# A change to a kernel

A Trainium2 kernel in raw Bass. Each change is traced through the code before it is run; then its result is given, and at the end why.

## The inputs

From the reference program:

~~~python
D_MODEL = 2048
BATCH = 1
SEQ = 1024
DEPTH = 1
MIX_WIDTH = D_MODEL
LRU_WIDTH = MIX_WIDTH // 2
LRU_BLOCKS = 8
LRU_BLOCK_DIM = LRU_WIDTH // LRU_BLOCKS
CONV_WIDTH = 4
LRU_C = 8.0
ATT_WIDTH = MIX_WIDTH - LRU_WIDTH
ATT_HEADS = 8
HEAD_DIM = ATT_WIDTH // ATT_HEADS
KV_LATENT = 256
IDX_HEADS = 16
IDX_DIM = 64
INDEX_TOPK = 256
Q_BLOCK = 128
REL_BUCKETS = 32
REL_MAX_DIST = 128
EPS = 1e-6
IN_SIZES = (
    LRU_WIDTH,
    LRU_WIDTH,
    ATT_HEADS * HEAD_DIM,
    KV_LATENT,
    ATT_WIDTH,
    IDX_HEADS * IDX_DIM,
    IDX_DIM,
    IDX_HEADS,
)
IN_COLS = sum(IN_SIZES)
IN_SPLITS = tuple(int(v) for v in np.cumsum(IN_SIZES)[:-1])
kernel_name = "hymba_rglru_dsa_hybrid"
_drawn_inputs = setup_inputs
def setup_inputs(seed: int = 0) -> dict:
    key = jax.random.key(seed)
    ks = jax.random.split(key, 20)
    f32 = jnp.float32
    nrm = lambda k, shape, scale: jax.random.normal(k, shape, f32) * scale
    a0 = jax.random.uniform(ks[9], (DEPTH, LRU_WIDTH), f32, 0.9, 0.999)
    s0 = a0 ** (1.0 / LRU_C)
    lam = jnp.log(s0) - jnp.log1p(-s0)
    return {
        "x": nrm(ks[0], (BATCH, SEQ, D_MODEL), 1.0),
        "norm_g": 1.0 + nrm(ks[1], (DEPTH, D_MODEL), 0.02),
        "w_in": nrm(ks[2], (DEPTH, D_MODEL, IN_COLS), D_MODEL ** -0.5),
        "conv_w": nrm(ks[3], (DEPTH, CONV_WIDTH, LRU_WIDTH), CONV_WIDTH ** -0.5),
        "conv_b": nrm(ks[4], (DEPTH, LRU_WIDTH), 0.01),
        "lru_wa": nrm(ks[5], (DEPTH, LRU_BLOCKS, LRU_BLOCK_DIM, LRU_BLOCK_DIM), LRU_BLOCK_DIM ** -0.5),
        "lru_ba": nrm(ks[6], (DEPTH, LRU_WIDTH), 0.01),
        "lru_wx": nrm(ks[7], (DEPTH, LRU_BLOCKS, LRU_BLOCK_DIM, LRU_BLOCK_DIM), LRU_BLOCK_DIM ** -0.5),
        "lru_bx": nrm(ks[8], (DEPTH, LRU_WIDTH), 0.01),
        "lru_lambda": lam,
        "ckv_norm_g": 1.0 + nrm(ks[10], (DEPTH, KV_LATENT), 0.02),
        "idx_k_norm_g": 1.0 + nrm(ks[11], (DEPTH, IDX_DIM), 0.02),
        "idx_k_norm_b": nrm(ks[12], (DEPTH, IDX_DIM), 0.01),
        "w_uk": nrm(ks[13], (DEPTH, ATT_HEADS, HEAD_DIM, KV_LATENT), HEAD_DIM ** -0.5),
        "w_uv": nrm(ks[14], (DEPTH, ATT_HEADS, KV_LATENT, HEAD_DIM), KV_LATENT ** -0.5),
        "w_out": nrm(ks[15], (DEPTH, MIX_WIDTH, D_MODEL), MIX_WIDTH ** -0.5),
        "rel_bias": nrm(ks[16], (REL_BUCKETS, ATT_HEADS), 0.5),
        "final_norm_g": 1.0 + nrm(ks[17], (D_MODEL,), 0.02),
    }
def setup_inputs(seed=0):
    import zlib
    import numpy as np
    out = dict(_drawn_inputs(seed))
    spreads = {}
    factors = {'norm_g': 4.841,
     'conv_b': 10.77,
     'lru_ba': 64.0,
     'lru_bx': 64.0,
     'ckv_norm_g': 8.0,
     'idx_k_norm_g': 8.0,
     'idx_k_norm_b': 8.0,
     'final_norm_g': 8.002}
    for name, (base, spread) in spreads.items():
        noise = np.random.default_rng([zlib.crc32(name.encode()), seed]).standard_normal(out[name].shape)
        drawn = base * np.exp(spread * noise) if base else spread * noise
        out[name] = __import__('jax').numpy.asarray(drawn.astype(out[name].dtype))
    for name, factor in factors.items():
        out[name] = (out[name] * factor).astype(out[name].dtype)
    return out
~~~

## The kernel

This version passes the check below. Parts that the changes do not touch are left out, as marked.

~~~python
import math
from contextlib import ExitStack
import concourse.bass as bass
from concourse import mybir
F32 = mybir.dt.float32
F32R = mybir.dt.float32r
BF16 = mybir.dt.bfloat16
ALU = mybir.AluOpType
ACT = mybir.ActivationFunctionType
AX = mybir.AxisListType
ds = bass.ds
P = 128
D = 2048
S = 1024
KT = D // P
QB = S // P
LRU = 1024
G = LRU // P
CONV = 4
NH = 8
HD = 128
C = 256
CT = C // P
IH = 16
ID = 64
TOPK = 256
BUCKETS = 32
MAX_DIST = 128
EPS = 1e-6
NT = 512
COL_XA, COL_GA, COL_Q, COL_CKV, COL_GB, COL_QI, COL_KI = 0, 1024, 2048, 3072, 3328, 4352, 5376
KW = ID + IH
PIECES = 4
PK = KT // PIECES
T_KW, T_C, T_QI, T_LRU, T_ATT = 0, 1, 3, 11, 27
TILES = 43
PARS = (CONV + 4) * G + CT + 2
XB = 4
AHEAD = 3
FIRST_SCORED = TOPK // P
UNITS = 2 * (QB - FIRST_SCORED)
SKIP = FIRST_SCORED * P
IXN = (S - SKIP) // 2
ALL_TOKENS = [(0, 0, NT), (NT, NT, NT)]
IX_TOKENS = [(0, SKIP, IXN), (NT, SKIP + IXN, IXN)]
FULL = sum((q + 1) * P for q in range(QB))
OFF = [P * q * (q + 1) // 2 for q in range(QB)]
SCORED = FULL - OFF[FIRST_SCORED]
NEG = -3.0e38
TAKEN = -3.38e38
BIG = 1.0e30
ROUNDS = TOPK // 8
BR = 3 * P
COPIES = P // NH
OC = 512
OCH = D // OC
OPK = 2
OP = KT // OPK
HALF_T = 4
CHUNKS = 2 * OCH
def off(q):
    return OFF[q] - OFF[FIRST_SCORED]
class Tally:
    def __init__(self, sem):
        self.sem, self.base, self.n = sem, 0, 0
    def did(self, ins):
        ins.then_inc(self.sem, 1)
        self.n += 1
        return self.base + self.n
    def now(self):
        return self.base + self.n
    def enter(self, i, per):
        self.start, self.per = self.base + self.n, per
        self.base, self.n = self.start + i * per, 0
    def leave(self, count):
        assert self.n == self.per, (self.n, self.per)
        self.base, self.n = self.start + count * self.per, 0
def layer(nc, a, out):
    x, w_in, w_out = a["x"][0], a["w_in"][0], a["w_out"][0]
    yl_d = nc.dram_tensor("y_lru_dram", [G, P, S], F32).ap()
    q_d = nc.dram_tensor("q_dram", [NH, P, S], F32).ap()
    gate_d = nc.dram_tensor("gate_dram", [NH, P, S], F32).ap()
    c_d = nc.dram_tensor("c_dram", [CT, P, S], F32).ap()
    wk_d = nc.dram_tensor("wuk_dram", [NH, P, CT, HD], F32).ap()
    bias_h = nc.dram_tensor("bias_rows", [NH, P * BR], F32)
    bias_d = bias_h.ap()
    ctx = ExitStack()
    with ctx:
        def sem(name):
            return ctx.enter_context(nc.semaphore(name))
        def alloc(stack):
            return lambda name, shape, dt=F32: stack.enter_context(nc.sbuf_tensor(name, shape, dt))
        sb = alloc(ctx)
        hT_hi = sb("hT_hi", [P, KT, S], F32R)
        hT_lo = sb("hT_lo", [P, KT, S], F32R)
        ident = sb("ident", [P, P])
        causal = sb("causal", [P, P])
        par_t = sb("par_t", [P, PARS])
        conv_w = par_t[:, 0:CONV * G].rearrange("p (j g) -> p j g", g=G)
        lru_p = par_t[:, CONV * G:(CONV + 4) * G].rearrange("p (k g) -> p k g", g=G)
        c_g = par_t[:, PARS - 4:PARS - 2]
        k_gb = par_t[0:ID, PARS - 2:PARS]
        decay = sb("decay", [P, 2, G])
        sp_t = sb("sp_t", [P, 5, G])
        eps = sb("eps", [P, 1])
        pause = sb("pause", [P, 1])
        stat = sb("stat", [P, 3 * XB])
        w_nat = sb("w_nat", [P, QB, IH])
        g_col = sb("g_col", [P, KT])
        sums = sb("sums", [P, QB, 3])
        sb("line_pad", [P, 8])
        ph = ExitStack()
        sbp = alloc(ph)
        w_raw = sbp("w_raw", [P, PIECES, PK, P])
        w_hi = sbp("w_hi", [P, PIECES, PK, P], F32R)
        w_lo = sbp("w_lo", [P, PIECES, PK, P], F32R)
        p0 = ExitStack()
        s0 = alloc(p0)
        xin = s0("xin", [P, XB, D])
        kw_hi = s0("kw_hi", [P, KT, KW], F32R)
        kw_lo = s0("kw_lo", [P, KT, KW], F32R)
        junk = s0("junk", [P, D], BF16)
        par_rows = s0("par_rows", [PARS, P])
        g_rows = s0("g_rows", [KT, P])
        onehot = s0("onehot", [BUCKETS, BR])
        rel = s0("rel", [BUCKETS, NH])
        rel_wide = s0("rel_wide", [BUCKETS, NH, COPIES])
        bias_sb = s0("bias_sb", [NH * COPIES, BR])
        p0.close()
        scores = sbp("scores", [P, SCORED])
        pb = ExitStack()
        sB = alloc(pb)
        ki_hi = sB("ki_hi", [P, S], F32R)
        ki_lo = sB("ki_lo", [P, S], F32R)
        pa = ExitStack()
        sA = alloc(pa)
        kw_sb = sA("kw_sb", [KW, S])
        k_t = sA("k_t", [ID, S])
        c_sb = sA("c_sb", [P, CT, S])
        c_sq = sA("c_sq", [P, CT, S])
        c_rs = sA("c_rs", [P, S])
        ones_k = sA("ones_k", [ID, ID])
        ones_c = sA("ones_c", [P, P])
        pa.close()
        stack_a1 = sB("stack_a1", [P, S], F32R)
        stack_b1 = sB("stack_b1", [P, S], F32R)
# ... lines 147 to 149 left out
        stack_a, stack_b = [stack_a0, stack_a1], [stack_b0, stack_b1]
        pb.close()
        pc = ExitStack()
        sC = alloc(pc)
        rg = sC("rg", [P, S])
        pu = ExitStack()
        xc_lo = alloc(pu)("xc_lo", [P, S], F32R)
        pu.close()
        av = sC("av", [P, S])
        ig = sC("ig", [P, S])
        pu = ExitStack()
        sU = alloc(pu)
        wuk = sU("wuk", [P, NH, C])
        wuk_t0 = sU("wuk_t0", [P, NH * CT // 2, HD])
        pu.close()
        pu = ExitStack()
        wuk_t1 = alloc(pu)("wuk_t1", [P, NH * CT // 2, HD])
        pu.close()
        wuk_t = [wuk_t0, wuk_t1]
        xc = sC("xc", [P, S])
        pu = ExitStack()
        xc_hi = alloc(pu)("xc_hi", [P, S], F32R)
        pu.close()
        th = sC("th", [P, S])
        sg = sC("sg", [P, S])
        w_gates = sC("w_gates", [P, 2, P])
        mask_at = 4 * (3 * PIECES * PK * P + SCORED + 6 * S + 2 * P)
        mask = sC("mask", [P, FULL], BF16)
        top8 = sC("top8", [P, QB, 8])
        wg_hi = sC("wg_hi", [P, 2, P], F32R)
        wg_lo = sC("wg_lo", [P, 2, P], F32R)
        pc.close()
        ph.close()
        ph = ExitStack()
        s3 = alloc(ph)
        c_t = s3("c_t", [P, CT, S])
        kT = [s3(f"kT{i}", [P, S]) for i in range(2)]
        vN = [s3(f"vN{i}", [P, QB, HD]) for i in range(2)]
        prob_sb = s3("prob_sb", [P, (8 + 7 + 6) * P])
        pT0 = s3("pT0", [P, 6, 2 * P])
        pT1 = s3("pT1", [P, 8, 2 * P])
        qT1 = s3("qT1", [P, S])
        qT0 = s3("qT0", [P, S])
        qT = [qT0, qT1]
        gate = s3("gate", [P, 2, 2 * P])
        wk = s3("wk", [P, CT, HD])
        wk_lo = s3("wk_lo", [P, CT, HD], F32R)
        wv = [s3(f"wv{i}", [P, CT, HD]) for i in range(2)]
        tb = [s3(f"tb{i}", [P, 2 * P]) for i in range(2)]
        yf = s3("yf", [P, 2 * P])
        before = 4 * (CT * S + 6 * S + 21 * P + 14 * 2 * P + 4 * P + 4 * CT * HD + 4 * P + 2 * P)
        assert before == mask_at
        s3("mask_kept", [P, FULL], BF16)
        yl_raw = s3("yl_raw", [P, NT])
        wk_hi = s3("wk_hi", [P, CT, HD], F32R)
        pT = [pT0, pT1]
        ph.close()
        ph = ExitStack()
        s4 = alloc(ph)
        wo_raw = s4("wo_raw", [P, 4, OPK, OC])
        gf_bc = s4("gf_bc", [P, D])
        wo_lo = s4("wo_lo", [P, 2, OPK, OC], F32R)
        res01 = s4("res01", [P, 2, D])
        s4("wo_pad", [P, P])
        wo_hi = s4("wo_hi", [P, 2, OPK, OC], F32R)
        res23 = s4("res23", [P, 2, D])
        res = [res01[:, 0, :], res01[:, 1, :], res23[:, 0, :], res23[:, 1, :]]
        junk4 = s4("junk4", [P, OC], BF16)
        ssq = s4("ssq", [P, HALF_T, OCH])
        fstat = s4("fstat", [P, 3, HALF_T])
        ph.close()
        latent = slice(G - CT, G)
        c_hi, c_lo = hT_hi[:, latent, :], hT_lo[:, latent, :]
        PS = [ctx.enter_context(nc.psum_tensor(f"ps{i}", [P, S], F32)) for i in range(4)]
        PJ, X = PS[0:2], PS[2:4]
        PROB_AT = [15 * P, 16 * P, 18 * P, 8 * P, 0, 15 * P, 8 * P, 0]
        prob = [prob_sb[:, PROB_AT[q]:PROB_AT[q] + (q + 1) * P] for q in range(QB)]
        LG = [PS[0][:, 0:NT], PS[0][:, NT:S], PS[1][:, 0:NT], PS[1][:, NT:S], PS[2], PS[0], PS[1], PS[2]]
        LAST = [3, 4, 4, 5, 5, 4, 3, 3]
# ... lines 229 to 235 left out
        small_cp = sem("small_cp")
        bias_in = sem("bias_in")
# ... lines 238 to 247 left out
        rel_made = sem("rel_made")
# ... lines 249 to 252 left out
        x_tp = sem("x_tp")
# ... lines 254 to 339 left out
        dve_step = sem("dve_step")
        pool_step = sem("pool_step")
        def scored(stack, rows):
            return stack[rows, SKIP:S].rearrange("p (n s) -> p n s", s=IXN)
        def projected(par, rows):
            return PJ[par][rows, :].rearrange("p (n s) -> p n s", s=NT)[:, :, 0:IXN]
        def out_piece(n):
            j = n // 2
            if n % 2 == 0:
                return wo_hi[:, j % 2, :, :], wo_lo[:, j % 2, :, :]
            return hT_hi[:, OPK * j:OPK * (j + 1), 0:OC], hT_lo[:, OPK * j:OPK * (j + 1), 0:OC]
        def w_rows(c0, n):
            v = w_in.rearrange("(j k p) e -> j p k e", j=PIECES, p=P)
            return [v[j, :, :, ds(c0, n)] for j in range(PIECES)]
        block = ctx.enter_context(nc.Block())
        @block.sync
        def _(sp):
            def weights(t, c0, n=P):
                for j, src in enumerate(w_rows(c0, n)):
                    sp.wait_ge(w_lo_s, 4 * t + j + 1)
                    sp.dma_start(w_raw[:, j, :, 0:n], src).then_inc(w_in_s[j], 16)
            def x_load(i):
                sp.dma_start(xin[:, i, :], x[i * P:(i + 1) * P, :]).then_inc(x_in[i], 16)
            def x_next(i):
                sp.wait_ge(x_tp, 2 * (i - XB) + 2)
                sp.dma_start(xin[:, i % XB, :], x[i * P:(i + 1) * P, :]).then_inc(x_rest[i - XB], 16)
            sp.dma_start(g_rows[:, :], a["norm_g"][0].rearrange("(k p) -> k p", p=P)).then_inc(g_in, 16)
            x_load(0)
# ... lines 368 to 394 left out
            weights(T_QI + 2, COL_QI + 2 * P)
            sp.wait_ge(c_done, 4 * CT)
            for t in range(CT):
                sp.dma_start(c_d[t], c_sb[:, t, :]).then_inc(c_st, 16)
            with sp.Fori(0, 5) as i:
                weights(T_QI + 3 + i, COL_QI + 3 * P + i * P)
            def lru_loads(g):
                weights(T_LRU + 2 * g, COL_XA + g * P)
                weights(T_LRU + 1 + 2 * g, COL_GA + g * P)
            def gate_loads(g):
                sp.wait_ge(gates_mm, g + 1)
                sp.dma_start(w_gates[:, 0, :], a["lru_wa"][0, ds(g, 1)].rearrange("o i j -> (o i) j")
                             ).then_inc(gw_in, 16)
                sp.dma_start(w_gates[:, 1, :], a["lru_wx"][0, ds(g, 1)].rearrange("o i j -> (o i) j")
                             ).then_inc(gw_in, 16)
# ... lines 410 to 417 left out
            def att_loads(h):
                weights(T_ATT + 2 * h, COL_Q + h * P)
                weights(T_ATT + 1 + 2 * h, COL_GB + h * P)
            def att_stores(h):
                sp.wait_ge(pj_free[1], h + T_ATT // 2 + 2)
                sp.dma_start(q_d[ds(h, 1)].rearrange("o p s -> (o p) s"), av[:, :]).then_inc(q_st, 16)
                sp.wait_ge(pj_free[0], h + (T_ATT + 1) // 2 + 2)
                sp.dma_start(gate_d[ds(h, 1)].rearrange("o p s -> (o p) s"), rg[:, :]).then_inc(gate_st, 16)
# ... lines 426 to 431 left out
            for k in range(2):
                sp.wait_ge(wuk_cp, k + 1)
                sp.dma_start(wk_d[k * NH // 2:(k + 1) * NH // 2].rearrange("h c t d -> c h t d"),
                             wuk_t[k][:, :, :].rearrange("c (h t) d -> c h t d", t=CT)).then_inc(wuk_st, 16)
            with sp.Fori(2, NH) as h:
                att_loads(h)
                att_stores(h - 1)
            def kv_loads(h, p, early=False):
                sp.wait_ge(wk_lo_s, h + 1)
                sp.dma_start(wk[:, :, :], wk_d[ds(h, 1)].rearrange("o p t d -> (o p) t d")).then_inc(kv_ld[p], 16)
                if not early:
                    sp.wait_ge(kv_mm_s, 4 * h - 4)
                sp.dma_start(wv[p][:, :, :], a["w_uv"][0, ds(h, 1)].rearrange("o (t p) d -> (o p) t d", p=P)
                             ).then_inc(kv_ld[p], 16)
            def qb_loads(h, p):
                sp.dma_start(qT[p][:, :], q_d[ds(h, 1)].rearrange("o p s -> (o p) s")).then_inc(qb_ld[p], 16)
                src = bias_d[ds(h, 1), P - 1:P - 1 + P * (BR - 1)].rearrange("o (p m) -> (o p) m", p=P)[:, 0:2 * P]
                sp.dma_start(tb[p][:, :], src).then_inc(qb_ld[p], 16)
            def tail_loads(h):
                for k in range(2):
                    sp.wait_ge(yl_lo, 2 * h + k + 1)
                    sp.dma_start(yl_raw[:, :], yl_d[ds(h, 1), :, k * NT:(k + 1) * NT].rearrange(
                        "o p s -> (o p) s")).then_inc(yl_ld, 16)
            def head_loads(h, p):
                kv_loads(h, p)
                sp.wait_ge(lg_used, 8 * h - 8)
                qb_loads(h, p)
                tail_loads(h - 1)
            sp.wait_ge(c_st, 16 * CT)
            sp.wait_ge(w_lo_s, 4 * TILES + 4)
            sp.dma_start(c_t[:, :, :], c_d.rearrange("t p s -> p t s")).then_inc(c_ld, 16)
# ... lines 463 to 477 left out
            v_out = w_out.rearrange("(j k p) e -> j p k e", j=OP, p=P)
            def out_weights(cg, chunk, js=range(OP)):
                for j in js:
                    sp.wait_ge(wo_lo_s, 8 * cg + j + 1)
                    sp.dma_start(wo_raw[:, j % 4, :, :], v_out[j, :, :, ds(chunk * OC, OC)]
                                 ).then_inc(wo_in[j % 4], 16)
# ... lines 484 to 491 left out
            def token_rows(th, q):
                return slice((th * HALF_T + q) * P, (th * HALF_T + q + 1) * P)
            def residual(th, q):
                sp.dma_start(res[q], x[token_rows(th, q), :]).then_inc(res_in, 16)
            def stores(th):
                for q in range(HALF_T):
                    for k in range(2):
                        sp.wait_ge(f_out, 2 * (HALF_T * th + q) + k + 1)
                        half = slice(k * D // 2, (k + 1) * D // 2)
                        sp.dma_start(out[0, token_rows(th, q), half], res[q][:, half]).then_inc(out_st[q], 16)
# ... lines 502 to 524 left out
        def _(pool):
# ... lines 526 to 535 left out
            def gain(j, n):
                return g_col[:, j * PK:(j + 1) * PK].rearrange("p (k o) -> p k o", o=1).broadcast_to([P, PK, n])
            def scale_kw(j):
                pool.wait_ge(w_in_s[j], 16)
                part = w_raw[:, j, :, 0:KW]
                nc.gpsimd.tensor_tensor(part, part, gain(j, KW), ALU.mult).then_inc(kw_g_s, 1)
            def cut_kw(j):
                part = slice(j * PK, (j + 1) * PK)
                pool.wait_ge(kw_g_s, j + 1)
                nc.gpsimd.tensor_copy(kw_hi[:, part, :], w_raw[:, j, :, 0:KW]).then_inc(w_hi_s, 1)
                pool.wait_ge(w_hi_s, j + 1)
                nc.gpsimd.tensor_tensor(kw_lo[:, part, :], w_raw[:, j, :, 0:KW], kw_hi[:, part, :].bitcast(F32),
                                        ALU.subtract).then_inc(w_lo_s, 1)
# ... lines 549 to 554 left out
            def low(t):
                for j in range(PIECES):
                    part = w_raw[:, j, :, :]
                    pool.wait_ge(w_in_s[j], 16 * t + 16)
                    nc.gpsimd.tensor_tensor(part, part, gain(j, P), ALU.mult).then_inc(w_g_s, 1)
                    pool.wait_ge(w_hi_s, 4 * t + j + 1)
                    nc.gpsimd.tensor_tensor(w_lo[:, j, :, :], part, w_hi[:, j, :, :].bitcast(F32), ALU.subtract
                                            ).then_inc(w_lo_s, 1)
# ... lines 563 to 566 left out
            def low_wk(h, p):
                pool.wait_ge(wk_hi_s, h + 1)
                nc.gpsimd.tensor_tensor(wk_lo[:, :, :], wk[:, :, :], wk_hi[:, :, :].bitcast(F32), ALU.subtract
                                        ).then_inc(wk_lo_s, 1)
# ... lines 571 to 574 left out
            def gate_loads(h):
                for r in range(4):
                    pool.wait_ge(o_used, 4 * h + r + 3)
                    pool.dma_start(gate[:, r % 2, :], gate_d[ds(h, 1), :, 2 * r * P:2 * (r + 1) * P].rearrange(
                        "o p s -> (o p) s")).then_inc(gate_ld[r % 2], 16)
# ... lines 580 to 596 left out
        def _(act):
# ... lines 598 to 608 left out
            def square(i):
                act.wait_ge(x_in[i] if i < XB else x_rest[i - XB], 16)
                step.did(nc.scalar.activation(junk[:, :], xin[:, i % XB, :], ACT.Square,
                                              accum_out=stat[:, i % XB:i % XB + 1]))
            def root_x(i):
                act.wait_ge(act_step, i + 2)
                nc.scalar.activation(stat[:, XB + i % XB:XB + i % XB + 1], stat[:, i % XB:i % XB + 1], ACT.Sqrt,
                                     scale=1.0 / D, bias=eps[:, :]).then_inc(x_sd, 1)
            def high_x(i):
                for j in range(2):
                    act.wait_ge(x_tp, 2 * i + j + 1)
                    nc.scalar.activation(
                        hT_hi[:, 8 * j:8 * j + 8, i * P:(i + 1) * P],
                        X[j][:, :].rearrange("p (t s) -> p t s", s=P), ACT.Copy).then_inc(h_hi, 1)
            def high(t, js=range(PIECES)):
                for j in js:
                    act.wait_ge(w_g_s, 4 * t + j - 3)
                    act.wait_ge(w_used, 4 * t + j + 1)
                    nc.scalar.activation(w_hi[:, j, :, :], w_raw[:, j, :, :], ACT.Copy).then_inc(w_hi_s, 1)
            act.wait_ge(eps_made, 1)
            s = step.did(nc.scalar.activation(junk[:, 0:1], eps[:, :], ACT.Sqrt))
            act.wait_ge(act_step, s)
            square(0)
            root_x(0)
            square(1)
            root_x(1)
            for i in range(QB):
                high_x(i)
                if i + 2 < QB:
                    square(i + 2)
                    root_x(i + 2)
                if XB <= i:
                    high(1, [i - XB])
            act.wait_ge(small_tp, 1)
            nc.scalar.activation(par_t[:, :], X[1][:, 0:PARS], ACT.Copy).then_inc(small_cp, 1)
            act.wait_ge(bias_mm, 1)
            nc.scalar.activation(bias_sb[:, :], X[0][:, 0:BR], ACT.Copy).then_inc(bias_cp, 1)
            act.wait_ge(kw_used, 1)
            nc.scalar.activation(kw_sb[:, :], PJ[0][0:KW, :], ACT.Copy).then_inc(pj_free[0], 1)
            high(2)
            act.wait_ge(w_used, done(1))
            nc.scalar.activation(c_sb[:, 0, :], PJ[1][:, :], ACT.Copy).then_inc(pj_free[1], 1)
            act.wait_ge(pj_free[1], 2)
            nc.scalar.activation(c_sq[:, 0, :], c_sb[:, 0, :], ACT.Square).then_inc(c_sq_s, 1)
            act.wait_ge(k_dev, 1)
            nc.scalar.activation(k_t[:, :], kw_sb[0:ID, :], ACT.Square).then_inc(k_sq, 1)
            high(3)
            act.wait_ge(w_used, done(2))
            nc.scalar.activation(c_sb[:, 1, :], PJ[0][:, :], ACT.Copy).then_inc(pj_free[0], 1)
            act.wait_ge(pj_free[0], 3)
            nc.scalar.activation(c_sq[:, 1, :], c_sb[:, 1, :], ACT.Square).then_inc(c_sq_s, 1)
            act.wait_ge(k_var, 1)
            nc.scalar.activation(k_t[:, :], X[1][0:ID, :], ACT.Sqrt, bias=eps[0:ID, :]).then_inc(k_sd, 1)
            act.wait_ge(k_nrm, 1)
            nc.scalar.activation(k_t[:, :], kw_sb[0:ID, :], ACT.Identity, scale=k_gb[:, 0:1],
                                 bias=k_gb[:, 1:2]).then_inc(k_ln, 1)
            act.wait_ge(k_ln, 1)
            nc.scalar.activation(ki_hi[0:ID, :], k_t[:, :], ACT.Copy).then_inc(k_ln, 1)
            nc.scalar.activation(ki_hi[ID:P, :], k_t[:, :], ACT.Copy).then_inc(k_ln, 1)
            high(4)
            act.wait_ge(sp_in, 1)
            nc.scalar.activation(sp_t[:, 1, :], sp_t[:, 0, :], ACT.Exp).then_inc(sp_exp, 1)
            act.wait_ge(c_var, 1)
            act.wait_ge(bias_st, 16)
            nc.scalar.activation(c_rs[:, :], X[1][:, :], ACT.Sqrt, bias=eps[:, :]).then_inc(c_sd, 1)
            act.wait_ge(ki_done, 2)
            act.wait_ge(w_tp, 1)
            def stacks(t, par):
                act.wait_ge(w_used, done(t))
                act.wait_ge(ix_mm, t * UNITS - UNITS * (T_QI - 1))
                a, b = slice(0, ID), slice(ID, P)
                nc.scalar.activation(scored(stack_a[par], a), projected(par, a), ACT.Copy).then_inc(st_hi, 1)
                nc.scalar.activation(scored(stack_b[par], b), projected(par, b), ACT.Copy).then_inc(st_hi, 1)
            def relus(t, ms):
                for m in ms:
                    q = FIRST_SCORED + m % (UNITS // 2)
                    w = (q + 1) * P
                    k = t * UNITS + (m - UNITS * T_QI)
                    act.wait_ge(ix_mm, k + 1 + 2 * UNITS)
                    act.wait_ge(ix_acc, k + 7)
                    nc.scalar.activation(relu[m % 2][:, 0:w], X[m % 2][:, 0:w], ACT.Relu).then_inc(ix_relu, 1)
            def act_b(t, par):
                stacks(t - 1, 1 - par)
                for j in range(PIECES):
                    high(t + 1, [j])
                    relus(t - 1, range(min(4 * j, UNITS), min(4 * j + 4, UNITS)))
            act_b(T_QI + 1, 0)
            act.wait_ge(c_st, 16 * CT)
            with act.Fori(0, 3) as i:
                act_b(i * 2 + (T_QI + 2), 1)
# ... lines 699 to 702 left out
            def lru(g, first=False):
# ... lines 704 to 710 left out
                act.wait_ge(gw_in, g * 32 + 32)
                nc.scalar.activation(wg_hi[:, :, :], w_gates[:, :, :], ACT.Copy).then_inc(wg_hi_s, 1)
                act.wait_ge(pj_free[1], g + T_LRU // 2 + 2)
                nc.scalar.activation(xc_hi[:, :], xc[:, :], ACT.Copy).then_inc(xc_hi_s, 1)
                high(g * 2 + (T_LRU + 2))
                act.wait_ge(gates_mm, g + 2)
# ... lines 717 to 733 left out
            def high_wk(p, turn):
                act.wait_ge(kv_ld[p], turn * 32 + 32)
                nc.scalar.activation(wk_hi[:, :, :], wk[:, :, :], ACT.Copy).then_inc(wk_hi_s, 1)
            def att(h, last):
                high(h * 2 + (T_ATT + 1))
                act.wait_ge(w_used, h * 8 + done(T_ATT))
                act.wait_ge(q_st, h * 16 + 16)
                nc.scalar.activation(av[:, :], PJ[1][:, :], ACT.Copy, scale=-HD ** -0.5).then_inc(pj_free[1], 1)
                if not last:
                    high(h * 2 + (T_ATT + 2))
                else:
                    act.wait_ge(c_ld, 16)
                    act.wait_ge(w_used, 4 * (TILES - 1) + G // PK + 4)
                    nc.scalar.activation(c_hi, c_t[:, :, :], ACT.Copy).then_inc(c_hi_s, 1)
                    high_wk(0, 0)
                act.wait_ge(w_used, h * 8 + done(T_ATT + 1))
# ... lines 750 to 761 left out
            def kv(h, p, part, ks=range(2)):
                for k in ks:
                    act.wait_ge(kv_mm_s, 4 * h + 2 * part + k + 1)
                    src = X[1][:, k * NT:(k + 1) * NT]
                    if part == 0:
                        dst = kT[p][:, k * NT:(k + 1) * NT]
                    else:
                        dst, src = vN[p][:, 4 * k:4 * k + 4, :], src.rearrange("p (t d) -> p t d", d=HD)
                    nc.scalar.activation(dst, src, ACT.Copy).then_inc(kv_cp, 1)
            def softexp(h, q):
                act.wait_ge(lg_used, 8 * h + q + 1)
                nc.scalar.activation(prob[q], prob[q], ACT.Exp, scale=-1.0,
                                     bias=sums[:, q, 0:1], accum_out=sums[:, q, 1:2]).then_inc(p_exp, 1)
            def p_copy(h, q):
                act.wait_ge(p_tp, 8 * h + q + 4)
                if q % 2 == 0:
                    act.wait_ge(ro_mm, 4 * h + q // 2 + 3)
                nc.scalar.activation(pT[(q // 2) % 2][:, 0:q + 1, (q % 2) * P:(q % 2) * P + P],
                                     LG[q][:, 0:(q + 1) * P].rearrange("p (t s) -> p t s", s=P),
                                     ACT.Copy).then_inc(p_cp, 1)
            def act_head(h, p, turn=None, last=False):
                for q in range(QB):
# ... lines 784 to 815 left out
            act_head(7, 1, last=True)
            def out_high(cg, js):
                for j in js:
                    act.wait_ge(wo_in[j % 4], 32 * cg + 16 * (j // 4) + 16)
                    act.wait_ge(wo_used, 8 * cg + j + 1)
                    nc.scalar.activation(wo_hi[:, j % 2, :, :], wo_raw[:, j % 4, :, :], ACT.Copy
                                         ).then_inc(wo_hi_s, 1)
            def squares(cg, c, half=None):
                for q in range(HALF_T):
                    act.wait_ge(o_add, 4 * cg + q + 9)
                    act.wait_ge(o_sq, 4 * cg + q + 1)
                    nc.scalar.activation(junk4[:, :], res[q][:, ds(c * OC, OC)], ACT.Square,
                                         accum_out=ssq[:, q, ds(c, 1)]).then_inc(o_sq, 1)
                    if half == 1:
                        root_mean(q, 1)
                if half == 0:
                    root_mean(0, HALF_T)
            def root_mean(q, n):
                act.wait_ge(f_tot, 1 if n > 1 else q + 2)
                nc.scalar.activation(fstat[:, 1, q:q + n], fstat[:, 0, q:q + n], ACT.Sqrt, scale=1.0 / D,
                                     bias=eps[:, :]).then_inc(f_sd, 1)
            out_high(0, range(2))
            def last_high(ns):
                for n in ns:
                    act.wait_ge(wo_in[n % 4], 32 * (CHUNKS - 2) + 16 * (n // 4) + 16)
                    if n % 2 == 0:
                        act.wait_ge(wo_used, OP * (CHUNKS - 2) + n // 2 + 1)
                    nc.scalar.activation(out_piece(n)[0], wo_raw[:, n % 4, :, :], ACT.Copy).then_inc(wo_hi_s, 1)
            with act.Fori(0, OCH - 1) as c:
                out_high(c, range(2, OP))
# ... lines 846 to 861 left out
        def _(pe):
# ... lines 863 to 869 left out
            pe.wait_ge(g_in, 16)
            nc.tensor.transpose(X[0][:, 0:KT], g_rows[:, :], ident[0:KT, 0:KT]).then_inc(g_tp, 1)
            pe.wait_ge(g_made, 1)
            def triple(o, j, k, tok):
                kt = j * PK + k
                hi, lo = hT_hi[:, kt, tok], hT_lo[:, kt, tok]
                whi, wlo = w_hi[:, j, k, :], w_lo[:, j, k, :]
                nc.tensor.matmul(o, wlo, hi, start=(kt == 0), stop=False)
                nc.tensor.matmul(o, whi, lo, start=False, stop=False)
                return nc.tensor.matmul(o, whi, hi, start=False, stop=(kt == KT - 1))
            def turn_x(i):
                pe.wait_ge(x_norm, i + 1)
                for j in range(2):
                    if i > 0:
                        pe.wait_ge(h_lo, 2 * i - 1 + j)
                    for n in range(8):
                        last = nc.tensor.transpose(X[j][:, n * P:(n + 1) * P],
                                                   xin[:, i % XB, (8 * j + n) * P:(8 * j + n + 1) * P], ident[:, :])
                    last.then_inc(x_tp, 1)
            def keys_tokens(at, n):
                for kt in range(KT):
                    if kt % PK == 0:
                        pe.wait_ge(w_lo_s, PIECES + kt // PK + 1)
                    o, tok = PJ[0][0:KW, at:at + n], slice(at, at + n)
                    nc.tensor.matmul(o, kw_lo[:, kt, :], hT_hi[:, kt, tok], start=(kt == 0), stop=False)
                    nc.tensor.matmul(o, kw_hi[:, kt, :], hT_lo[:, kt, tok], start=False, stop=False)
                    last = nc.tensor.matmul(o, kw_hi[:, kt, :], hT_hi[:, kt, tok], start=False, stop=(kt == KT - 1))
                return last
            def project_tile(t, par, turn, between=None, parts=ALL_TOKENS, js=range(PIECES), last_part=True):
                pe.wait_ge(pj_free[par], turn + 1)
                for j in js:
                    pe.wait_ge(w_lo_s, 4 * t + j + 1 + PIECES)
                    for k in range(PK):
                        kt = j * PK + k
                        for at, tok, n in parts:
                            last = triple(PJ[par][:, at:at + n], j, k, slice(tok, tok + n))
                        if k == PK - 1 and last_part:
                            last.then_inc(w_used, 1)
                        if between:
                            between(kt)
            turn_x(0)
            for i in range(QB):
                if i + 1 < QB:
                    turn_x(i + 1)
                if i < XB:
                    pe.wait_ge(h_lo, 2 * i + 2)
                    keys_tokens(i * P, P)
                else:
                    project_tile(T_C, 1, 0, parts=ALL_TOKENS[:1], js=[i - XB], last_part=False)
            pe.wait_ge(h_lo, 2 * QB)
            keys_tokens(NT, NT).then_inc(kw_used, 1)
            pe.wait_ge(small_in, 16 * 8)
            nc.tensor.transpose(X[1][:, 0:PARS], par_rows[:, :], ident[0:PARS, 0:PARS]).then_inc(small_tp, 1)
            pe.wait_ge(rel_made, 1)
            nc.tensor.matmul(X[0][:, 0:BR], rel_wide[:, :, :].rearrange("b h c -> b (h c)"), onehot[:, :],
                             start=True, stop=True).then_inc(bias_mm, 1)
            project_tile(T_C, 1, 0, parts=ALL_TOKENS[1:])
            pe.wait_ge(small_cp, 1)
            pe.wait_ge(pj_free[0], 2)
            pe.wait_ge(bias_cp, 1)
            pe.wait_ge(ones_made, 1)
            for n in range(2):
                last = nc.tensor.matmul(X[0][0:ID, n * NT:(n + 1) * NT], ones_k[:, :],
                                        kw_sb[0:ID, n * NT:(n + 1) * NT], start=True, stop=True)
            last.then_inc(k_mean, 1)
            project_tile(2, 0, 1)
            pe.wait_ge(k_sq, 1)
            for n in range(2):
# ... lines 938 to 940 left out
            for q in range(QB):
                last = nc.tensor.transpose(X[0][:, q * IH:(q + 1) * IH], kw_sb[ID:KW, q * P:(q + 1) * P],
                                           ident[ID:KW, ID:KW])
            last.then_inc(w_tp, 1)
# ... lines 945 to 952 left out
            def score(t, par, turn, ms, first=False):
                for m in ms:
# ... lines 955 to 971 left out
                    last.then_inc(ix_mm, 1)
            def step_b(t, par, turn, first=False, parts=IX_TOKENS):
                before = turn - 1 + par
                project_tile(t, par, turn, between=lambda kt: score(
                    t - 1, 1 - par, before, range(kt - 3, kt - 2) if 3 <= kt < UNITS + 3 else [], first), parts=parts)
# ... lines 977 to 1009 left out
            def keys(o, k):
                for t in range(CT):
                    hi, lo = (hT[:, G - CT + t, k * NT:(k + 1) * NT] for hT in (hT_hi, hT_lo))
                    nc.tensor.matmul(o, wk_lo[:, t, :], hi, start=(t == 0), stop=False)
                    nc.tensor.matmul(o, wk_hi[:, t, :], lo, start=False, stop=False)
                    last = nc.tensor.matmul(o, wk_hi[:, t, :], hi, start=False, stop=(t == CT - 1))
                return last
# ... lines 1017 to 1036 left out
            def logits(h, q, p, turn):
                w = (q + 1) * P
                if q == 0:
                    pe.wait_ge(qb_ld[p], turn * 32 + 32)
                    pe.wait_ge(kv_cp, 4 * h + 2)
                pe.wait_ge(p_cp, 8 * h + q + 5 - LAST[q])
                for n in range(0, w, NT):
                    e = min(n + NT, w)
                    last = nc.tensor.matmul(LG[q][:, n:e], qT[p][:, q * P:(q + 1) * P], kT[p][:, n:e],
                                            start=True, stop=True)
                last.then_inc(lg_mm, 1)
            def turn_p(h, q):
                pe.wait_ge(p_norm, 8 * h + q + 1)
                for t in range(q + 1):
                    last = nc.tensor.transpose(LG[q][:, t * P:(t + 1) * P], prob[q][:, t * P:(t + 1) * P],
                                               ident[:, :])
                last.then_inc(p_tp, 1)
# ... lines 1054 to 1104 left out
            def banks(u, q):
                return PS[2 * u + q // 2][:, (q % 2) * NT:(q % 2) * NT + OC]
# ... lines 1107 to 1144 left out
        def _(dve):
# ... lines 1146 to 1153 left out
            def chain(ins):
                dve.wait_ge(dve_step, step.did(ins))
            def hold():
                nc.vector.memset(pause[:, :], 0.0)
            nc.vector.memset(eps[:, :], EPS).then_inc(eps_made, 1)
            nc.vector.memset(par_rows[:, :], 0.0).then_inc(rows_clear, 1)
            dve.wait_ge(g_tp, 1)
            nc.vector.tensor_copy(g_col[:, :], X[0][:, 0:KT]).then_inc(g_made, 1)
            def norm_x(i):
                dve.wait_ge(x_sd, i + 1)
                root, inverse = (stat[:, k * XB + i % XB:k * XB + i % XB + 1] for k in (1, 2))
                chain(nc.vector.reciprocal(inverse, root))
                nc.vector.tensor_scalar(xin[:, i % XB, :], xin[:, i % XB, :], inverse, None, ALU.mult
                                        ).then_inc(x_norm, 1)
            def low_x(i):
                for j in range(2):
                    dve.wait_ge(h_hi, 2 * i + j + 1)
                    part = (slice(None), slice(8 * j, 8 * j + 8), slice(i * P, (i + 1) * P))
                    tt(hT_lo[part], X[j][:, :].rearrange("p (t s) -> p t s", s=P),
                       hT_hi[part].bitcast(F32), ALU.subtract).then_inc(h_lo, 1)
            norm_x(0)
            for i in range(QB):
                if i + 1 < QB:
                    norm_x(i + 1)
                low_x(i)
            dve.wait_ge(bias_in, 32)
            nc.vector.tensor_copy(rel_wide[:, :, :], rel[:, :].rearrange("b (h o) -> b h o", o=1).broadcast_to(
                [BUCKETS, NH, COPIES])).then_inc(rel_made, 1)
            dve.wait_ge(x_tp, 2 * QB)
            chain(nc.vector.memset(ones_k[:, :], 1.0 / ID))
            nc.vector.memset(ones_c[:, :], 1.0 / C).then_inc(ones_made, 1)
            chain(nc.vector.memset(scores[:, :], 0.0))
            dve.wait_ge(consts, 1)
            for q in range(FIRST_SCORED, QB):
                s = step.did(nc.vector.tensor_copy(scores[:, off(q) + q * P:off(q) + (q + 1) * P], causal[:, :]))
            dve.wait_ge(dve_step, s)
            dve.wait_ge(small_cp, 1)
            lam = lru_p[:, 3, :]
            chain(nc.vector.tensor_scalar(sp_t[:, 4, :], lam, -1.0, None, ALU.mult))
            chain(nc.vector.tensor_scalar(sp_t[:, 2, :], sp_t[:, 4, :], 0.0, None, ALU.max))
            tt(sp_t[:, 0, :], sp_t[:, 4, :], lam, ALU.min).then_inc(sp_in, 1)
            dve.wait_ge(k_mean, 1)
            tt(kw_sb[0:ID, :], kw_sb[0:ID, :], X[0][0:ID, :], ALU.subtract).then_inc(k_dev, 1)
            dve.wait_ge(k_sd, 1)
            chain(nc.vector.reciprocal(k_t[:, :], k_t[:, :]))
            tt(kw_sb[0:ID, :], kw_sb[0:ID, :], k_t[:, :], ALU.mult).then_inc(k_nrm, 1)
            dve.wait_ge(w_tp, 1)
            nc.vector.tensor_scalar(w_nat[:, :, :], X[0][:, 0:QB * IH].rearrange("p (q h) -> p q h", h=IH),
                                    IH ** -0.5 * ID ** -0.5, None, ALU.mult).then_inc(w_nat_s, 1)
            dve.wait_ge(k_ln, 3)
            tt(ki_lo[0:ID, :], k_t[:, :], ki_hi[0:ID, :].bitcast(F32), ALU.subtract).then_inc(ki_done, 1)
            tt(ki_lo[ID:P, :], k_t[:, :], ki_hi[0:ID, :].bitcast(F32), ALU.subtract).then_inc(ki_done, 1)
            dve.wait_ge(sp_exp, 1)
            z, s_, q_, p_ = (sp_t[:, k, :] for k in (1, 3, 4, 0))
            chain(nc.vector.tensor_scalar(s_, z, 2.0, None, ALU.add))
            chain(nc.vector.reciprocal(s_, s_))
# ... lines 1210 to 1216 left out
            chain(nc.vector.tensor_scalar(decay[:, 0, :], p_, 8.0, None, ALU.mult))
            nc.vector.tensor_scalar(decay[:, 1, :], p_, -8.0, None, ALU.mult).then_inc(dec_s, 1)
            def stacks(t, par):
                dve.wait_ge(st_hi, t * 2 - 2 * (T_QI - 1))
                a, b = slice(0, ID), slice(ID, P)
                tt(scored(stack_a[par], b), projected(par, a), scored(stack_a[par], a).bitcast(F32), ALU.subtract)
                tt(scored(stack_b[par], a), projected(par, b), scored(stack_b[par], b).bitcast(F32), ALU.subtract
                   ).then_inc(pj_free[par], 1)
            def norm_latent(j):
                tok = slice(j * S // 4, (j + 1) * S // 4)
                if j == 0:
                    dve.wait_ge(c_sd, 1)
                chain(nc.vector.reciprocal(c_rs[:, tok], c_rs[:, tok]))
                for t in range(CT):
                    stt(c_sb[:, t, tok], c_sb[:, t, tok], c_g[:, t:t + 1], c_rs[:, tok], ALU.mult, ALU.mult
                        ).then_inc(c_done, 1)
# ... lines 1233 to 1245 left out
            def dve_b(t, par, first=False):
                stacks(t - 1, 1 - par)
                add_scores(t - 1, first)
# ... lines 1249 to 1255 left out
            def top_rounds(n):
                for _ in range(n):
                    for q in range(FIRST_SCORED, QB):
                        found = step.did(nc.vector.max(top8[:, q, :], scores[:, off(q):off(q) + (q + 1) * P]))
                    dve.wait_ge(dve_step, found)
                    hold()
                    for q in range(FIRST_SCORED, QB):
                        left = scores[:, off(q):off(q) + (q + 1) * P]
                        marked = step.did(nc.vector.match_replace(left, top8[:, q, :], left, TAKEN))
                    dve.wait_ge(dve_step, marked)
                    hold()
# ... lines 1267 to 1296 left out
            def finish_gate(h):
                dve.wait_ge(d_sig, h + 1)
                dve.wait_ge(gate_st, h * 16 + 16)
                tt(rg[:, :], PJ[0][:, :], ig[:, :], ALU.mult).then_inc(pj_free[0], 1)
# ... lines 1301 to 1328 left out
            def normalise(h, q):
                dve.wait_ge(p_exp, 8 * h + q + 1)
                chain(nc.vector.reciprocal(sums[:, q, 2:3], sums[:, q, 1:2]))
                nc.vector.tensor_scalar(prob[q], prob[q], sums[:, q, 2:3], None, ALU.mult).then_inc(p_norm, 1)
            def gated(h, r):
                dve.wait_ge(ro_mm, 4 * h + r + 5)
                dve.wait_ge(gate_ld[r % 2], h * 32 + 16 * (r // 2) + 16)
                dve.wait_ge(y_att, 4 * h + r + 1)
                tt(yf[:, :], X[1][:, (r % 2) * NT:(r % 2) * NT + 2 * P], gate[:, r % 2, :], ALU.mult).then_inc(o_used, 1)
            def cut_y(h, r):
                tok = slice(2 * r * P, 2 * (r + 1) * P)
                dve.wait_ge(o_used, 4 * h + r + 5)
                y3 = yf[:, :].rearrange("p (o s) -> p o s", o=1)
                chain(nc.vector.tensor_copy(hT_hi[:, ds(h + G, 1), tok], y3))
                tt(hT_lo[:, ds(h + G, 1), tok], y3, hT_hi[:, ds(h + G, 1), tok].bitcast(F32), ALU.subtract
                   ).then_inc(y_att, 1)
            def low_y(h, k):
                dve.wait_ge(yl_hi, 2 * h + k + 1)
                piece = (slice(None), ds(h, 1), slice(k * NT, (k + 1) * NT))
                tt(hT_lo[piece], yl_raw[:, :].rearrange("p (o s) -> p o s", o=1),
                   hT_hi[piece].bitcast(F32), ALU.subtract).then_inc(yl_lo, 1)
# ... lines 1350 to 1386 left out
            def add_residual(cg, c, u, half=None):
                for q in range(HALF_T):
                    if q < HALF_T - 1 or half == 1:
                        dve.wait_ge(o_mm, cg * (HALF_T - 1) + q + 1)
                    else:
                        dve.wait_ge(wo_used, cg * OP + OP + 2)
                    r = res[q][:, ds(c * OC, OC)]
                    tt(r, PS[2 * u + q // 2][:, (q % 2) * NT:(q % 2) * NT + OC], r, ALU.add).then_inc(o_add, 1)
                    if half == 1:
                        final_norm(cg, q, 1)
                if half == 0:
                    final_norm(cg, 0, HALF_T)
            def final_norm(cg, q, n):
                dve.wait_ge(o_sq, 4 * cg + q + n + 1)
                nc.vector.reduce_sum(fstat[:, 0, q:q + n], ssq[:, q:q + n, :], AX.X).then_inc(f_tot, 1)
                dve.wait_ge(f_sd, 1 if n > 1 else q + 2)
                chain(nc.vector.reciprocal(fstat[:, 2, q:q + n], fstat[:, 1, q:q + n]))
                for k in range(q, q + n):
                    for part in (slice(0, D // 2), slice(D // 2, D)):
                        stt(res[k][:, part], res[k][:, part], fstat[:, 2, k:k + 1], gf_bc[:, part],
                            ALU.mult, ALU.mult).then_inc(f_out, 1)
# ... lines 1408 to 1415 left out
def distance_buckets():
    import numpy as np
    dist = np.maximum(2 * P - 1 - np.arange(BR), 0)
    exact = BUCKETS // 2
    far = exact + (np.log(np.maximum(dist, 1) / exact) / math.log(MAX_DIST / exact)
                   * (BUCKETS - exact)).astype(np.int64)
    bucket = np.where(dist < exact, dist, np.minimum(far, BUCKETS - 1))
    hot = (np.arange(BUCKETS)[:, None] == bucket[None, :]).astype(np.float32)
    hot[BUCKETS - 1] -= 1.0
    return np.ascontiguousarray(-hot)
_INS = ["x", "norm_g", "w_in", "conv_w", "conv_b", "lru_wa", "lru_ba", "lru_wx", "lru_bx", "lru_lambda",
        "ckv_norm_g", "idx_k_norm_g", "idx_k_norm_b", "w_uk", "w_uv", "w_out", "rel_bias", "final_norm_g"]
def kernel(**inputs):
# ... lines 1429 to 1435 left out
    for name, v in values.items():
        arrays[f"in_{name}"] = v
        aps[name] = nc.dram_tensor(f"in_{name}", v.shape, mybir.dt.from_np(v.dtype), kind="ExternalInput").ap()
    out = nc.dram_tensor("out_0", (1, S, D), F32, kind="ExternalOutput").ap()
# ... lines 1440 to 1443 left out
~~~

## The check

Each version is built for the chip and then run in the instruction-level simulator with its race detector on. The run must end, and the outputs must be finite and agree with the reference within bounds. A version can fail by a data race, a semaphore race, a deadlock, NaN or inf, wrong values, a read of memory that it has not written, or a refusal by the build. The simulator fills memory that was never written with NaN and refuses most reads of bytes that still belong to an earlier tile.

## Change 1, to the kernel above

~~~diff
--- before.py
+++ after.py
@@ -91,24 +91,28 @@
         def alloc(stack):
             return lambda name, shape, dt=F32: stack.enter_context(nc.sbuf_tensor(name, shape, dt))
         sb = alloc(ctx)
+        eps = sb("eps", [P, 1])
+        pause = sb("pause", [P, 1])
+        stat = sb("stat", [P, 16])
+        sums = sb("sums", [P, QB, 3])
+        g_col = sb("g_col", [P, KT])
+        sb("line_pad", [P, 24])
         hT_hi = sb("hT_hi", [P, KT, S], F32R)
         hT_lo = sb("hT_lo", [P, KT, S], F32R)
         ident = sb("ident", [P, P])
         causal = sb("causal", [P, P])
-        par_t = sb("par_t", [P, PARS])
+        pw = ExitStack()
+        sW = alloc(pw)
+        w_nat = sW("w_nat", [P, QB, IH])
+        par_t = sW("par_t", [P, PARS + 4])
         conv_w = par_t[:, 0:CONV * G].rearrange("p (j g) -> p j g", g=G)
         lru_p = par_t[:, CONV * G:(CONV + 4) * G].rearrange("p (k g) -> p k g", g=G)
         c_g = par_t[:, PARS - 4:PARS - 2]
         k_gb = par_t[0:ID, PARS - 2:PARS]
-        decay = sb("decay", [P, 2, G])
-        sp_t = sb("sp_t", [P, 5, G])
-        eps = sb("eps", [P, 1])
-        pause = sb("pause", [P, 1])
-        stat = sb("stat", [P, 3 * XB])
-        w_nat = sb("w_nat", [P, QB, IH])
-        g_col = sb("g_col", [P, KT])
-        sums = sb("sums", [P, QB, 3])
-        sb("line_pad", [P, 8])
+        decay = sW("decay", [P, 2, G])
+        sp_t = sW("sp_t", [P, 5, G])
+        pw.close()
+        wk_hi = sb("wk_hi", [P, CT, HD], F32R)
         ph = ExitStack()
         sbp = alloc(ph)
         w_raw = sbp("w_raw", [P, PIECES, PK, P])
@@ -117,15 +121,15 @@
         p0 = ExitStack()
         s0 = alloc(p0)
         xin = s0("xin", [P, XB, D])
-        kw_hi = s0("kw_hi", [P, KT, KW], F32R)
-        kw_lo = s0("kw_lo", [P, KT, KW], F32R)
+        kw_hi = s0("kw_hi", [P, KT, 96], F32R)[:, :, 0:KW]
+        kw_lo = s0("kw_lo", [P, KT, 96], F32R)[:, :, 0:KW]
         junk = s0("junk", [P, D], BF16)
         par_rows = s0("par_rows", [PARS, P])
         g_rows = s0("g_rows", [KT, P])
         onehot = s0("onehot", [BUCKETS, BR])
+        bias_sb = s0("bias_sb", [NH * COPIES, BR])
+        rel_wide = s0("rel_wide", [BUCKETS, NH, COPIES])
         rel = s0("rel", [BUCKETS, NH])
-        rel_wide = s0("rel_wide", [BUCKETS, NH, COPIES])
-        bias_sb = s0("bias_sb", [NH * COPIES, BR])
         p0.close()
         scores = sbp("scores", [P, SCORED])
         pb = ExitStack()
@@ -175,9 +179,9 @@
         w_gates = sC("w_gates", [P, 2, P])
         mask_at = 4 * (3 * PIECES * PK * P + SCORED + 6 * S + 2 * P)
         mask = sC("mask", [P, FULL], BF16)
-        top8 = sC("top8", [P, QB, 8])
         wg_hi = sC("wg_hi", [P, 2, P], F32R)
         wg_lo = sC("wg_lo", [P, 2, P], F32R)
+        top8 = sC("top8", [P, QB, 8])
         pc.close()
         ph.close()
         ph = ExitStack()
@@ -201,7 +205,6 @@
         assert before == mask_at
         s3("mask_kept", [P, FULL], BF16)
         yl_raw = s3("yl_raw", [P, NT])
-        wk_hi = s3("wk_hi", [P, CT, HD], F32R)
         pT = [pT0, pT1]
         ph.close()
         ph = ExitStack()
@@ -640,7 +643,7 @@
                 if XB <= i:
                     high(1, [i - XB])
             act.wait_ge(small_tp, 1)
-            nc.scalar.activation(par_t[:, :], X[1][:, 0:PARS], ACT.Copy).then_inc(small_cp, 1)
+            nc.scalar.activation(par_t[:, 0:PARS], X[1][:, 0:PARS], ACT.Copy).then_inc(small_cp, 1)
             act.wait_ge(bias_mm, 1)
             nc.scalar.activation(bias_sb[:, :], X[0][:, 0:BR], ACT.Copy).then_inc(bias_cp, 1)
             act.wait_ge(kw_used, 1)
@@ -911,11 +914,11 @@
             for i in range(QB):
                 if i + 1 < QB:
                     turn_x(i + 1)
-                if i < XB:
+                if i in (1, 3):
                     pe.wait_ge(h_lo, 2 * i + 2)
-                    keys_tokens(i * P, P)
-                else:
-                    project_tile(T_C, 1, 0, parts=ALL_TOKENS[:1], js=[i - XB], last_part=False)
+                    keys_tokens((i - 1) * P, 2 * P)
+                elif i > 3:
+                    project_tile(T_C, 1, 0, parts=ALL_TOKENS[:1], js=[i - 4], last_part=False)
             pe.wait_ge(h_lo, 2 * QB)
             keys_tokens(NT, NT).then_inc(kw_used, 1)
             pe.wait_ge(small_in, 16 * 8)
~~~

### Trace

1. The hunks, in order.
   - The small persistent tensors `eps`, `pause`, `stat` (now 16 wide), `sums`, `g_col` and a 24-wide `line_pad` move ahead of `hT_hi`.
   - `w_nat`, `par_t` (now 72 wide), `decay` and `sp_t` go on stack `pw`, which closes at once. `wk_hi` is then allocated over them.
   - `kw_hi` and `kw_lo` get a row pitch of 96 with a slice to `KW`. In `p0` the tail becomes `onehot`, `bias_sb`, `rel_wide`, `rel`.
   - `top8` moves after `wg_lo`.
   - `wk_hi` leaves phase 3.
   - The ACT copy writes `par_t[:, 0:PARS]`.
   - PE calls `keys_tokens` at i = 1 and 3 with 256 tokens, and `js=[i - 4]` for i > 3.

2. Does the persistent area still fit?
   - Before: hT 131072, ident and causal 1024, small tensors 272+64+160+4+4+48+512+64+96+32 = 1256, so 133352.
   - After: 4+4+64+96+64+96 = 328, then 131072+1024, then `pw` = 512+288+64+160 = 1024, which equals `wk_hi` = 2·128·4 = 1024. The total is 133448, which is 96 bytes more.

3. Phase totals against about 208 KiB, starting from 133448:
   - `p0`: 24576 + 32768 + 2·6144 + 4096 + 512 + 512 + 1536 + 1536 + 512 + 32 = 78368, giving 211816.
   - `pa`: 24576 + scores 16896 + ki 8192 + kw_sb 4096 + k_t 4096 + c_sb 8192 + c_sq 8192 + c_rs 4096 + ones_k 256 + ones_c 512 = 79104, giving 212552.
   - `pc`: `mask_at` 67072 + 9216 + 2048 + 256 = 78592, giving 212040.
   - Phase 3: 67072 + 9216 + 2048 = 78336.
   - Phase 4 is 75376.
   - If each allocation were rounded to 32 bytes, the base would be 384+131072+1024+1024 = 133504 and `pa` 212608. The tightest spare is about 200 bytes, so everything printed fits. Lines 147 to 149 are hidden, and their phase grows only by the same small base shift.

4. Could the `mask` carry-over break? Both `mask` and `mask_kept` sit at `mask_at` after the same base. The `assert` concerns sizes that do not change, so the offsets agree.

5. Is `wk_hi` written while its shared bytes are still needed? It covers `w_nat`, `par_t`, `decay`, `sp_t`. The first write is `high_wk(0, 0)` inside `att` with `last`, after `act.wait_ge(w_used, 4 * (TILES - 1) + G // PK + 4)` and `kv_ld[p]`.
   - `w_nat` feeds the index scoring, `par_t` and `decay` the LRU part. Both end before the last attention tiles.
   - PE cannot run those tiles without `pj_free`. DVE raises `pj_free[0]` in `finish_gate`, behind its LRU work in its strict FIFO.
   - ACT's own reads come earlier on its own FIFO.
   - `eps`, `sums` and `g_col`, which are needed later, were taken out of the shared bytes. The bodies of `lru` and `add_scores` are partly left out, so no late reader can be excluded there, but none is printed.

6. Are `par_t` views correct? PARS = 64 + 4 = 68. `c_g` is columns 64:66 and `k_gb` 66:68, all inside the written 0:68. Columns 68 to 71 are never written, and no printed line reads them. The copy has 68 columns on both sides.

7. The new `p0` offsets, from the phase base: `kw_hi` 57344–63488, `kw_lo` –69632, `junk` –73728, `par_rows` –74240, `g_rows` –74752, `onehot` –76288, `bias_sb` –77824, `rel_wide` –78336, `rel` –78368. The `pa` tensors over them: `k_t` 53760–57856, `c_sb` –66048, `c_sq` –74240, `c_rs` –78336, `ones_k` –78592, `ones_c` –79104.
   - `c_sb`, `k_t` and `c_sq` against `kw_hi`/`kw_lo`: ACT has passed `act.wait_ge(kw_used, 1)`, and PE signals that after its last keys matmul.
   - `c_sq` against `junk`: ACT wrote `junk` itself, and `root_x(7)` waits for `act_step` after `square(7)`.
   - `c_sq[:, 1]` against `par_rows`: ACT waited for `small_tp`.
   - `c_rs` against `g_rows`, `onehot`, `rel_wide`: `g_tp` is long past and ACT waited for `bias_mm`. Against `bias_sb`: `act.wait_ge(bias_st, 16)` stands directly before the write.

8. Is `ones_k` over `rel` a race? This overlap is new. `rel` arrives by DMA, covered by `dve.wait_ge(bias_in, 32)`, and its only printed reader is the DVE `tensor_copy` into `rel_wide`. The next DVE instruction is the memset of `ones_k`, preceded by `x_tp`, a count that does not prove the copy complete. It is a write after a read on one engine. The Trainium skill's VectorE page says the next op does not start until the pipe empties; its warning is about same-engine reads after writes, and no DVE instruction reads freshly written `rel` here. The memset writes after the copy has consumed its inputs. PE reads `rel_wide`, which ends at 78336, exactly where `ones_k` begins, so the cross-engine reader stays outside.

9. `ones_c` begins at 78592, beyond all of `p0`. `scores` lies over `xin`, as before, guarded by `x_tp` 16.

10. The padded `kw_hi` rows: pool writes `kw_hi[:, part, :]` as [128, 4, 80], matching `w_raw[:, j, :, 0:KW]`, and `bitcast(F32)` keeps the size. `hT_hi[part].bitcast(F32)` already does this on a stepped pattern. PE reads `kw_hi[:, kt, :]`, 80 contiguous columns. Gap columns are never read.

11. `top8` now takes 78336–78592, where phase 3 has nothing. `yl_raw` 76288–78336 now covers exactly `wg_hi` and `wg_lo`. Formerly it covered `top8` and most of those, so its needed order shrinks: the gate weights are finished with the LRU part, and `tail_loads` comes in phase 3.

12. PE loop by hand.
   - i = 0: `turn_x(1)` waits for `h_lo` 1 and 2, which come from tile 0. No keys.
   - i = 1: `turn_x(2)`, then `h_lo` ≥ 4, so tokens 0–255 have both halves; `keys_tokens(0, 256)`.
   - i = 2: `turn_x(3)` only.
   - i = 3: `turn_x(4)`, `h_lo` ≥ 8, `keys_tokens(256, 256)`.
   - i = 4..7: pieces 0..3 of `T_C`, as before.
   - End: tokens 512–1023. The coverage is complete.

13. Does the second `start=True` in PJ[0]'s first bank harm columns 0–255? It clears written-bits, not data, and the first group is already closed. Its kt = 0 matmul overwrites only 256–511. The groups are sequential.

14. Can the delayed keys cause a cycle? Their `w_lo_s` waits need only pool work on `w_raw`. Nothing feeding `x_norm`, `h_hi` or `h_lo` waits for keys before `kw_used`, and `turn_x(4)`'s load needs `x_tp` 2, raised by `turn_x(0)`. The order of increments is unchanged, so there is no cycle.

15. Weighing: no certain fault was found. The riskiest new accesses are the `ones_k` memset over `rel`, closed by the single DVE queue, and the first `wk_hi` write over `par_t` and `decay`, closed by the `w_used` wait behind `pj_free`. The remaining doubt is the hidden parts of `lru` and `add_scores` and how strictly the detector treats the same-engine overwrite. The forecast is a pass.

Verdict before the run: it passes the check (chance of passing: 81 in 100).

### Result

The version failed with a data race.

~~~text
RaceCondition: Single-core race (core 0)
WRITE(ones_k) without proper synchronization with prior op READ(rel) which is DVE instruction #36, but this WRITE is only synchronized with DVE instructions through #33.
Prior Instruction I-6737 : DVE TensorCopy wait:S[bias_in]>=32 out=[dt.float32@rel_wide_set:[[128, 32], [1, 128]]] in=[dt.float32@rel_set:[[8, 32], [1, 8], [0, 16]]]  update:S[rel_made]++1
Current Instruction I-6739 : DVE Memset wait:S[x_tp]>=16 out=[dt.float32@ones_k_set:[[64, 64], [1, 64]]] mode=Const constant=1015021568  update:S[dve_step]++1
~~~

## Trying a fix

Step 8 names this overlap but wrongly trusts the DVE queue to close it. `rel` moved to the end of `p0`, behind the padded `kw_hi` and `kw_lo`, so the `ones_k` memset (I-6739) covers it. Its reader is the copy into `rel_wide` (I-6737, DVE #36). The memset waits only for `x_tp` 16. PE raises that in `turn_x(7)`, whose last wait is `h_lo` 14, raised by the second subtract of `low_x(6)`. Counting the printed instructions, 3 + 16 + 14 gives #33; `low_x(7)` is #34 and #35. Nothing therefore orders #36 before the memset. A repair that keeps the new layout has to supply the copy's completion. The copy already raises `rel_made`, so waiting for 1 before the memset does that and keeps the new layout. No other printed overwrite shows the slip: `c_rs` waits for `bias_mm` and `bias_st`.

~~~diff
--- before.py
+++ after.py
@@ -1184,4 +1184,5 @@
                 [BUCKETS, NH, COPIES])).then_inc(rel_made, 1)
             dve.wait_ge(x_tp, 2 * QB)
+            dve.wait_ge(rel_made, 1)
             chain(nc.vector.memset(ones_k[:, :], 1.0 / ID))
             nc.vector.memset(ones_c[:, :], 1.0 / C).then_inc(ones_made, 1)
~~~

The memset of `ones_k` now follows the completion of the copy that read `rel`. The copy stands earlier on DVE and needs only `bias_in`, so the wait cannot form a cycle, and no count or address changes. The remaining risk is a later race that this one hid, chiefly `wk_hi` over `par_t`, `w_nat` and `decay`, whose readers are partly left out. Their likely order through `pj_free` and `w_used` favours a pass. Chance of passing: 84 in 100.

The patched version passed the check.

The pass confirms that waiting for the copy's own `rel_made` closes this race, and no further fault shows in the check; the patched version was not run on a chip. It cures the fault with one DVE wait. The memset can no longer overlap the copy, and no part of the change is given up. The forecast's risk over `wk_hi` did not appear. No other printed place needs mending.

## Why change 1 failed

The message shows the deciding rule for compute instructions of one engine: a write over bytes that an earlier one reads needs a wait or an explicit drain covering that read. Before the change `c_rs` covered `rel`, and its ACT write follows `bias_mm`, itself behind `rel_made`.

Neither version was run on a chip, so the runs do not show whether this overwrite would do harm there.

The trace in hindsight. Step 8 went wrong. It found the overlap and noted that `x_tp` is "a count that does not prove the copy complete", then closed with "The memset writes after the copy has consumed its inputs". That assumed the checker accepts queue order.

The printed code argued against this: `chain` and `dve.wait_ge(dve_step, found)` put waits between DVE instructions that share bytes, and `rel_made` was an increment DVE could have waited on but did not.

The step also cited the pipeline flush without its limit. The VectorE page adds that an instruction that is not held starts earlier. By its quadrant model this memset, with no input and an output in quadrant 0 like the copy's, is likely not held.

Step 15 listed the right access as riskiest, but called it closed "by the single DVE queue". The offsets of step 7, which place `ones_k` over `rel`, hold. Step 5 makes the same kind of argument when it rests ACT's earlier reads of the shared bytes on "its own FIFO"; by this rule such reads need a wait or an explicit drain too, and the patched run reported no race there.

To carry over. When a change to the allocation order lays a buffer over another, ask of every write into the shared bytes which semaphore wait or explicit drain covers, directly or through other waits, each earlier read and write of those bytes, even one by the preceding instruction on the same engine.
